# A change to a kernel

A Trainium2 kernel in raw Bass. Each change is traced through the code before it is run; then its result is given, and at the end why.

## The inputs

From the reference program:

~~~python
D_MODEL = 1024
BATCH = 1
SEQ = 256
DEPTH = 2
DEC_BATCH = 8
DEC_SEQ = 4
PAST_LEN = 2048
PAGE_SIZE = 128
D_MIX = D_MODEL
D_A = D_MIX // 4
D_B = D_MIX // 4
D_C = D_MIX // 4
D_D = D_MIX - D_A - D_B - D_C
CONV_A_W = 31
CONV_C_W = 3
CHUNK = 128
N_HEADS_B = 4
HD_B = D_B // N_HEADS_B
POOL_WINDOWS = (2, 4, 8, 16)
N_POOL_GROUPS = 4
POOL_GC = D_D // N_POOL_GROUPS
POOL_PAST = 15
D_IN = 2 * D_A + 2 * D_B + 3 * D_C + D_D
SPLIT_POINTS = (D_A, 2 * D_A, 2 * D_A + D_B, 2 * D_A + 2 * D_B, 2 * D_A + 2 * D_B + D_C,
                2 * D_A + 2 * D_B + 2 * D_C, 2 * D_A + 2 * D_B + 3 * D_C)
D_FF = (7 * D_MODEL) // 2
N_EXPERTS = 8
TOP_K = 2
MOE_BLOCK = 128
N_DENSE = (DEPTH + 1) // 2
N_MOE = DEPTH // 2
ALPHA = (2.0 * DEPTH) ** 0.25
BETA = (8.0 * DEPTH) ** -0.25
LN_EPS = 1e-5
kernel_name = "hymba_conv_gmlp_pool_deepnorm_decode"
~~~

The reference program's inputs, by name, type and shape:

~~~text
x_prompt: float32 [1, 256, 1024]
x_sample: float32 [8, 4, 1024]
state_conv_a: float32 [2, 8, 30, 256]
state_conv_c: float32 [2, 8, 2, 256]
state_pool_d: float32 [2, 8, 15, 256]
ln_in_g: float32 [1024]
ln_in_b: float32 [1024]
w_in: float32 [2, 1024, 2048]
conv_a_w: float32 [2, 31, 256]
conv_a_b: float32 [2, 256]
ln_a_g: float32 [2, 256]
ln_a_b: float32 [2, 256]
ln_v_g: float32 [2, 256]
ln_v_b: float32 [2, 256]
w_s: float32 [2, 4, 128, 128]
b_s: float32 [2, 4, 128]
conv_c_w: float32 [2, 3, 256]
w_pool: float32 [2, 4, 64, 64]
pool_scale: float32 [2, 256]
w_out: float32 [2, 1024, 1024]
ln_mix_g: float32 [2, 1024]
ln_mix_b: float32 [2, 1024]
w_ff_gate: float32 [1, 1024, 3584]
w_ff_up: float32 [1, 1024, 3584]
w_ff_down: float32 [1, 3584, 1024]
w_router: float32 [1, 1024, 8]
w_e_gate: float32 [1, 8, 1024, 3584]
w_e_up: float32 [1, 8, 1024, 3584]
w_e_down: float32 [1, 8, 3584, 1024]
ln_ffn_g: float32 [2, 1024]
ln_ffn_b: float32 [2, 1024]
~~~

## The kernel

This version passes the check below. Parts that the changes do not touch are left out, as marked.

~~~python
from contextlib import ExitStack
import numpy as np
import concourse.bass as bass
from concourse import mybir
ALU = mybir.AluOpType
ACT = mybir.ActivationFunctionType
AX_X = mybir.AxisListType.X
F32 = mybir.dt.float32
F32R = mybir.dt.float32r
I32 = mybir.dt.int32
U32 = mybir.dt.uint32
P = 128
DEPTH, D_MODEL, SEQ, DEC_BATCH, DEC_SEQ = 2, 1024, 256, 8, 4
N_SAMPLE = DEC_BATCH * DEC_SEQ
TOKENS = SEQ + N_SAMPLE
KB = D_MODEL // P
# ... lines 17 to 22 left out
D_FF, N_EXPERTS = 3584, 8
# ... lines 24 to 31 left out
SPLIT = 3
FPC = 2
CH = KB * FPC * P
GROUPS = FB // FPC
GC = 512
E_GROUPS = D_FF // GC
GB = GC // P
CPI = 6 * E_GROUPS
TABLED = N_EXPERTS - 2
assert CPI % SLOTS == 0 and CPI % SPLIT == 0
W = 128
# ... lines 43 to 55 left out
CST = [("ident", P), ("before", P), ("inv_count", MB * TOKENS), ("slot", W), ("rank8", N_EXPERTS),
# ... lines 57 to 59 left out
Z_BLOCKS = [2, 3, 0, 1, 6, 7, 4, 5, 14, 15, 12, 13, 8, 9, 10, 11]
# ... lines 61 to 65 left out
LN_AT = {n: sum(LN_BLOCKS[m] for m in LNS[:i]) for i, n in enumerate(LNS)}
DEFERRED = ["in", "mix0", "ffn0"]
OUT_AT = {n: sum(LN_BLOCKS[m] for m in LNS[:i] if m not in DEFERRED) for i, n in enumerate(LNS)}
# ... lines 69 to 71 left out
    at = 2 * KB + layer * VEC_LAYER
# ... lines 73 to 78 left out
    at = 0
# ... lines 80 to 84 left out
def build(nc, t_in, t_out):
    ctx = ExitStack()
    with ctx:
        def sb(name, shape, dt=F32):
            return ctx.enter_context(nc.sbuf_tensor(name, shape, dt))
        def sem(name):
            return ctx.enter_context(nc.semaphore(name))
        ring = [sb(f"ring{i}", [P, CH]) for i in range(SLOTS)]
        w_hi = [sb(f"w_hi{i}", [P, CH], F32R) for i in range(SPLIT)]
        w_lo = [sb(f"w_lo{i}", [P, CH], F32R) for i in range(SPLIT)]
# ... lines 95 to 117 left out
        assert odd_at + 2 * 4 * GB * W <= nc.sbuf_base
# ... lines 119 to 138 left out
        x_rows = nc.alloc_sbuf_tensor_at("x_rows", [P, 2, D_MODEL], F32, offset=h_at)
        r_tok = nc.alloc_sbuf_tensor_at("r_tok", [P, TT, D_MODEL], F32, offset=h_at + 2 * 4 * D_MODEL)
        token_rows = nc.dram_tensor("token_rows", [TT * P + TABLED * W, D_MODEL], F32, kind="Internal").ap()
        bank = [ctx.enter_context(nc.psum_tensor(f"bank{i}", [P, 512], F32)) for i in range(8)]
# ... lines 143 to 150 left out
        at = 0
        acc_a_w, at = part(work, at, MB, TC)
        sig_w, at = part(work, at, MB, TC)
        gv_w, at = part(work, at, MB, TC)
        gu_w, at = part(work, at, MB, TC)
        cc_w, at = part(work, at, MB, TC)
        acc_a, sig, gv, gu, cc = (v[:, :, 0:TOKENS] for v in (acc_a_w, sig_w, gv_w, gu_w, cc_w))
        vn, at = part(work, at, MB, TOKENS)
        sq_s, at = part(work, at, MB, TOKENS)
        acc_c, at = part(work, at, MB, LEN_C)
        sum_a, at = part(work, at, MB, LEN_D)
        sum_b, at = part(work, at, MB, LEN_D)
        v_tok, at = part(work, at, TT, MB * P)
        acc_p, at = part(work, at, MB, SEQ)
        last_prod, at = part(work, at, SEQ)
# ... lines 166 to 176 left out
        assert h_at + 2 * 4 * D_MODEL + 4 * TT * D_MODEL <= ext_at - 4 * (KB * TOKENS - OWN_AT)
# ... lines 178 to 187 left out
        at = 0
        gate_e, at = part(work, at, 2, GC)
# ... lines 190 to 196 left out
        h_tok_hi = over_work("h_tok_hi", [P, TT, D_MODEL])
        h_tok_lo = over_work("h_tok_lo", [P, TT, D_MODEL])
        sel = over_work("sel", [P, TT, 2 * W])
        at = 0
# ... lines 201 to 204 left out
        y_hi = [nc.alloc_sbuf_tensor_at(f"y_hi{e}", [P, KB, W], F32R, offset=o) for e, o in enumerate((ext_at, h_at))]
        y_lo = [nc.alloc_sbuf_tensor_at(f"y_lo{e}", [P, KB, W], F32R, offset=o + 4 * KB * W)
                for e, o in enumerate((ext_at, h_at))]
        y_rows = [nc.alloc_sbuf_tensor_at(f"y_rows{e}", [P, D_MODEL], F32, offset=ext_at + 4 * D_MODEL * e) for e in range(2)]
# ... lines 209 to 211 left out
        odd_hi = nc.alloc_sbuf_tensor_at("odd_hi", [P, GB * W], F32R, offset=odd_at)
        odd_lo = nc.alloc_sbuf_tensor_at("odd_lo", [P, GB * W], F32R, offset=odd_at + 4 * GB * W)
        a_hi = [v[:, 0:GB * W].rearrange("p (f n) -> p f n", f=GB) for v in (ad_hi, odd_hi)]
        a_lo = [v[:, 0:GB * W].rearrange("p (f n) -> p f n", f=GB) for v in (ad_lo, odd_lo)]
        bs_first = bs[:, 0, :, :].rearrange("p b t -> p (b t)")
        router_g, router_at = part(bs_first, 0, KB, N_EXPERTS)
        router_b, router_at = part(bs_first, router_at, KB, N_EXPERTS)
        router_sums, router_at = part(bs_first, router_at, 2, N_EXPERTS)
        two_halves, _ = part(bs_first, router_at, N_EXPERTS)
        at = OWN_AT
        slot_gate, at = part(ybuf, at, 2)
        item_pos, at = part(ybuf, at, TT, N_ITEMS)
        item_gate, at = part(ybuf, at, TT, N_ITEMS)
        logit, at = part(ybuf, at, TT, N_EXPERTS)
        logit_t, at = part(ybuf, at, TOKENS)
        key, at = part(ybuf, at, TT, N_EXPERTS)
        hot, at = part(ybuf, at, 2, TT, N_EXPERTS)
        hot1, hot2 = hot[:, 0, :, :], hot[:, 1, :, :]
        row_stats, at = part(ybuf, at, TT, 12)
        row_mean_var, at = part(ybuf, at, TT, 2)
        less_mean_rstd, at = part(ybuf, at, TT)
        logit_bias, at = part(ybuf, at, TT, N_EXPERTS)
        top_value, at = part(ybuf, at, TT, 8)
        top_index, at = part(ybuf, at, TT, 8)
        top_index = top_index.bitcast(U32)
        top_no, at = part(ybuf, at, TT, 2)
        chosen_wide, at = part(ybuf, at, 4 * N_EXPERTS)
        chosen = chosen_wide[:, 0:TT * N_EXPERTS].rearrange("p (t e) -> p t e", t=TT)
        cand_pos, at = part(ybuf, at, TT, CAND)
        cand_gate, at = part(ybuf, at, TT, CAND)
        col, at = part(ybuf, at, 8, TT)
        row_sum, at = part(ybuf, at, 2 * TT)
        less_mean, at = part(ybuf, at, TT)
        sq_sum, at = part(ybuf, at, TT)
        halves, at = part(ybuf, at, TT, 2)
        carrier, at = part(ybuf, at, 3 * TT)
        counts, at = part(ybuf, at, N_EXPERTS)
        is_extra, at = part(ybuf, at, CAND)
        extra_rank, at = part(ybuf, at, CAND)
        picked, at = part(ybuf, at, MAX_EXTRA, CAND)
        tmp, at = part(ybuf, at, max(MAX_EXTRA, CAND) * CAND)
        tab_f, at = part(ybuf, at, 1 + MAX_EXTRA)
        assert at <= KB * TOKENS
        def const(name, dims=None):
            a, n = cst_at(name)
            v = cst[:, a:a + n]
            return v.rearrange("p (a b) -> p a b", a=dims) if dims else v
        ident = const("ident")
        before = const("before")
        ring_in = [sem(f"ring_in{i}") for i in range(SLOTS)]
        x_in = [sem("x_in0"), sem("x_in1")]
        vec_in, cst_in, par_in = sem("vec_in"), sem("cst_in"), sem("par_in")
# ... lines 264 to 269 stand in the diff
        ln_ve, ln_rs, ln_xn, ln_out = sem("ln_ve"), sem("ln_rs"), sem("ln_xn"), sem("ln_out")
        h_scaled, h_done, sq_summed = sem("h_scaled"), sem("h_done"), sem("sq_summed")
        x_summed = sem("x_summed")
        ln_spread = sem("ln_spread")
        z_ready, z_act, z_dve = sem("z_ready"), sem("z_act"), sem("z_dve")
        z_scaled, rstd_ready = sem("z_scaled"), sem("rstd_ready")
        bias_hi, bias_lo, gate_scaled, up_scaled = sem("bias_hi"), sem("bias_lo"), sem("gate_scaled"), sem("up_scaled")
        conv_a, conv_c = sem("conv_a"), sem("conv_c")
        first_tap_a, first_tap_c = sem("first_tap_a"), sem("first_tap_c")
        side_prod, side_sum = sem("side_prod"), sem("side_sum")
        v_turned, v_tok_act = sem("v_turned"), sem("v_tok_act")
        mixed_b, b_sum, y_b = sem("mixed_b"), sem("b_sum"), sem("y_b")
        pool_sum, pooled, mapped_d, y_d = sem("pool_sum"), sem("pooled"), sem("mapped_d"), sem("y_d")
        w_out_done, ramp_done, wide_done = sem("w_out_done"), sem("ramp_done"), sem("wide_done")
        proj_ready, r_ready, r_summed = sem("proj_ready"), sem("r_ready"), sem("r_summed")
        gate_ready, up_ready, silu_done, act_done = (sem("gate_ready"), sem("up_ready"),
                                                     sem("silu_done"), sem("act_done"))
        down_chunk = sem("down_chunk")
        st_a, st_c, st_d, st_v, st_y = sem("st_a"), sem("st_c"), sem("st_d"), sem("st_v"), sem("st_y")
        router_set, bias_logits = sem("router_set"), sem("bias_logits")
        logits_ready, logits_out, logits_turned = sem("logits_ready"), sem("logits_out"), sem("logits_turned")
        r_turned, tok_stats, mix_var, mix_rstd = sem("r_turned"), sem("tok_stats"), sem("mix_var"), sem("mix_rstd")
        mean_rstd_ready, tok_full, x_full = sem("mean_rstd_ready"), sem("tok_full"), sem("x_full")
        gb_in, rows_scaled, top_diff = sem("gb_in"), sem("rows_scaled"), sem("top_diff")
        h_tok_hi_done, h_tok_lo_done = sem("h_tok_hi_done"), sem("h_tok_lo_done")
        pad_ready, r_start = sem("pad_ready"), sem("r_start")
        counts_out = sem("counts_out")
        r_hi_done, r_lo_done = sem("r_hi_done"), sem("r_lo_done")
        rows_staged, rows_out, row_sums = sem("rows_staged"), sem("rows_out"), sem("row_sums")
        row_num_set = sem("row_num_set")
        y_out, y_rows_out, token_row_ready = sem("y_out"), sem("y_rows_out"), sem("token_row_ready")
        y_rows_free = sem("y_rows_free")
        mix_rows_in = [sem(f"mix_rows_in{t}") for t in range(TT)]
        rows_mixed, y_turned, y_even, y_odd = sem("rows_mixed"), sem("y_turned"), sem("y_even"), sem("y_odd")
        less_mean_done, tok_sq, tok_var = sem("less_mean_done"), sem("tok_sq"), sem("tok_var")
        tok_rstd, tok_normed = sem("tok_rstd"), sem("tok_normed")
        slot_row_ready, x_rows_in = sem("slot_row_ready"), sem("x_rows_in")
        route, exp_done, chosen_ready, pos_ready = (sem("route"), sem("exp_done"),
                                                    sem("chosen_ready"), sem("pos_ready"))
        table_ready = sem("table_ready")
        chunk_done = sem("chunk_done")
        act_hi_done, act_lo_done = sem("act_hi_done"), sem("act_lo_done")
        in_hi_done, in_lo_done = sem("in_hi_done"), sem("in_lo_done")
        prods, summed_s = sem("prods"), sem("summed_s")
        pair_v, pair_v_sq, pair_a, pair_a_sq = sem("pair_v"), sem("pair_v_sq"), sem("pair_a"), sem("pair_a_sq")
        hi_done, lo_done = sem("hi_done"), sem("lo_done")
# ... lines 316 to 324 left out
        def samples_of(ext, b, past, lo, hi):
            return ext[:, b, past + SEQ:].rearrange("p (s l) -> p s l", s=DEC_BATCH)[:, :, lo:hi]
# ... lines 327 to 332 left out
        for layer in range(DEPTH):
            for j, c in enumerate(Z_CHUNKS):
                stream.append((t_in["w_in"][layer, 0, c], z_ready, 16 * layer + FPC * (j + 1)))
            for j, c in enumerate(OUT_CHUNKS):
# ... lines 337 to 352 left out
        CUT0 = len(split)
# ... lines 354 to 356 left out
        for g in range(E_GROUPS + 1):
            if g < E_GROUPS:
# ... lines 359 to 361 left out
        item_place = {c: p for p, c in enumerate(item_chunks)}
# ... lines 363 to 367 left out
        def before_split(p):
            return [(kind, g) for g in range(E_GROUPS) for kind, at in (
                ("silu", item_place["up", g, 1] + 2),
                ("act", item_place["up", g, 1] + 3),
                ("parts", item_place["gate", g + 1, 1] + 3 if g + 1 < E_GROUPS else CPI - 1),
# ... lines 373 to 389 left out
        def _(sp):
# ... lines 391 to 394 left out
            for c, (src, _, _) in enumerate(stream):
# ... lines 396 to 401 left out
                if c == 0:
                    sp.dma_start(ring[0][:, 0:CH // 2], src[:, 0:CH // 2]).then_inc(half_in, 16)
                    sp.dma_start(ring[0][:, CH // 2:CH], src[:, CH // 2:CH]).then_inc(ring_in[0], 16)
                    continue
# ... lines 406 to 408 left out
            sp.wait_ge(lo_done, CUT0)
            def load_item(i, expert):
                for p, (kind, g, half) in enumerate(item_chunks):
# ... lines 412 to 414 left out
                    sp.wait_ge(lo_done, i * CPI + CUT0 + p - SLOTS + 1)
# ... lines 416 to 437 left out
        def _(pe):
            mm = nc.tensor.matmul
            def keep_warm(b, n):
                for _ in range(n):
                    mm(bank[b][:, 384:512], ones[:, :], ones[:, :], start=True, stop=True)
            def token_sums(x):
                for t in range(TT):
                    rows = TILE_ROWS[t]
                    last = mm(bank[7][0:rows, 2 * t:2 * t + 2], x[:, t * P:t * P + rows], ones[:, 0:2],
                              start=True, stop=True)
                return last
            def ln_sums(name, x, sq, ready):
                n, nb = LNS.index(name), LN_BLOCKS[name]
                summed = name in SUMMED
                if summed:
                    use = SUMMED.index(name)
                    pe.wait_ge(r_summed, (KB - 1) * (use + 1))
                    mm(bank[MEAN_BANK[name]][:, 0:TOKENS], ones[:, :], r_sums[use], start=True, stop=False)
                left = [D_ORDER[7]] if name[:3] == "mix" else list(range(KB // 2, KB))
                for b in left if summed else range(KB // 2) if name == "in" else range(nb):
                    ready(b)
                    last = mm(bank[MEAN_BANK[name]][:, 0:TOKENS], ones[:, :], x[:, b, :],
                              start=(b == 0 and not summed), stop=(b == left[-1] if summed else b == nb - 1))
                if name == "in":
                    pe.wait_ge(x_summed, KB // 2 - 1)
                    last = mm(bank[MEAN_BANK[name]][:, 0:TOKENS], ones[:, :], sq[:, 0, :], start=False, stop=True)
# ... lines 464 to 481 left out
            def pair_sums(name, x, sq, pair, pair_sq, use):
                n = LNS.index(name)
                pe.wait_ge(pair, use)
                mm(bank[MEAN_BANK[name]][:, 0:TOKENS], ones[:, :], x, start=True, stop=True).then_inc(ln_mean, 1)
# ... lines 486 to 498 left out
            def w_parts(out, c, at, hi, lo, first, last):
                slot = cut_no(c) % SPLIT
                w1, w2 = w_hi[slot][:, at:at + P], w_lo[slot][:, at:at + P]
                for n, (w, x) in enumerate(((w1, hi), (w1, lo), (w2, hi))):
                    ins = mm(out, w, x, start=(first and n == 0), stop=(last and n == 2), skip_group_check=True)
                return ins
            def first_k(name, outs):
                pe.wait_ge(in_hi_done, in_cuts(name) + 1)
                for out, c, at in outs:
                    for n, w in enumerate((w_hi, w_lo)):
                        mm(out, w[cut_no(c) % SPLIT][:, at:at + P], x_hi[:, 0, 0:TC], start=(n == 0), stop=False,
                           skip_group_check=True)
                pe.wait_ge(in_lo_done, in_cuts(name) + 1)
                for out, c, at in outs:
                    mm(out, w_hi[cut_no(c) % SPLIT][:, at:at + P], x_lo[:, 0, 0:TC], start=False, stop=False,
                       skip_group_check=True)
            def z_first_chunk(c0, i, norm=None):
                c = c0 + i
                slot = cut_no(c) % SPLIT
                w_slots = {"hi": w_hi[slot], "lo": w_lo[slot]}
                x_parts = {"hi": x_hi, "lo": x_lo}
                order = (("hi", "hi"), ("lo", "hi"), ("hi", "lo")) if i == 0 else (("hi", "hi"), ("hi", "lo"), ("lo", "hi"))
                for turn, (w, x) in enumerate(order):
                    if w == "lo":
# ... lines 523 to 525 left out
                    elif turn == 0 and i == 0:
                        pe.wait_ge(half_hi, 1)
                    elif turn == 0:
                        pe.wait_ge(hi_done, cut_no(c) + 1)
                    for k in range(KB):
                        if i == 0 and turn == 0 and k == KB // 2:
                            pe.wait_ge(hi_done, 1)
                        if i == 0 and turn == 0:
                            pe.wait_ge(in_hi_done, in_cuts("in") + k + 1)
                        if i == 0 and x == "lo":
                            pe.wait_ge(in_lo_done, in_cuts("in") + k + 1)
                        for n in range(FPC * i, FPC * (i + 1)):
                            at = k * FPC * P + Z_BLOCKS[n] % FPC * P
                            last = mm(bank[n][:, 0:TC], w_slots[w][:, at:at + P], x_parts[x][:, k, 0:TC],
                                      start=(turn == 0 and k == 0), stop=(turn == 2 and k == KB - 1),
                                      skip_group_check=True)
                            if turn == 2 and k == KB - 1:
# ... lines 543 to 564 left out
            def z_block(layer, n, c0):
                if layer == 0 and n == 4:
                    c = c0 + n // FPC
                    slot, at = cut_no(c) % SPLIT, Z_BLOCKS[n] % FPC * P
                    for turn, (w, x) in enumerate(((w_hi, x_hi), (w_hi, x_lo), (w_lo, x_hi))):
                        pe.wait_ge(lo_done if turn == 2 else hi_done, cut_no(c) + 1)
                        for k in range(KB):
                            last = mm(bank[n][:, 0:TC], w[slot][:, k * FPC * P + at:k * FPC * P + at + P], x[:, k, 0:TC],
                                      start=(turn == 0 and k == 0), stop=(turn == 2 and k == KB - 1), skip_group_check=True)
# ... lines 574 to 584 left out
            def mixer(layer, c0, norm):
# ... lines 586 to 602 left out
                for b in range(MB):
                    pe.wait_ge(pooled, MB * layer + b + 1)
                    mm(bank[4 + b][:, 0:TOKENS], w_pool[:, layer, b, :], dd[:, b, :],
# ... lines 606 to 621 left out
                for b in range(MB):
                    for half in range(2):
                        head, lo = 2 * b + half, 64 * half
                        for t in range(2):
                            mm(bank[b][lo:lo + 64, t * P:(t + 1) * P], v_tok[:, t, head * 64:head * 64 + 64],
                               ws_t[:, layer, head, :], start=True, stop=True)
                        last = mm(bank[b][lo:lo + 64, SEQ:TOKENS], v_tok[0:N_SAMPLE, 2, head * 64:head * 64 + 64],
# ... lines 629 to 631 left out
                def project(d, j):
                    c = c1 + j
                    for kk in range(FPC):
                        k = Y_ORDER[j * FPC + kk]
                        at = kk * D_MODEL + d * P
                        last = mm(bank[(6 + d) % 8][:, 0:TOKENS], ring[c % SLOTS][:, at:at + P], y[:, k, :],
                                  start=(j == 0 and kk == 0), stop=(j == KB // FPC - 1 and kk == FPC - 1),
                                  skip_group_check=True)
# ... lines 640 to 651 left out
                for n, d in enumerate(EARLY):
                    project(d, 1)
                    if n == 4:
                        if layer:
                            pe.wait_ge(router_set, 4)
                            mm(bank[7][:, 300:316], ones[:, :], router_sums.rearrange("p a e -> p (a e)"), start=True,
# ... lines 658 to 660 left out
                for n, d in enumerate(EARLY):
# ... lines 662 to 678 left out
            def dense(c0, norm):
                first = [(which, f) for which in range(2) for f in range(FPC)]
                pe.wait_ge(lo_done, cut_no(c0) + 2)
                pe.wait_ge(bias_lo, DEFERRED.index("mix0") + 1)
                first_k("mix0", [(bank[2 * f + which][:, 0:TC], c0 + which, f * P) for which, f in first])
                for k in range(1, KB):
# ... lines 685 to 687 left out
                    for which, f in first:
# ... lines 689 to 706 left out
                def down(f, d):
                    at = f % 2 * TOKENS
                    return w_parts(bank[(6 + d) % 8][:, 0:TOKENS], c0 + f // FPC, f % FPC * D_MODEL + d * P,
# ... lines 710 to 746 left out
            for n, k in enumerate(D_ORDER):
                pe.wait_ge(r_hi_done, n + 1)
                mm(bank[1][0:2 * N_EXPERTS, 0:TOKENS], router_parts[:, k, :], x_hi[:, k, 0:TOKENS], start=(n == 0), stop=False,
                   skip_group_check=True)
            for n, k in enumerate(D_ORDER):
                pe.wait_ge(r_lo_done, n + 1)
                last = mm(bank[1][0:N_EXPERTS, 0:TOKENS], router_parts[:, k, 0:N_EXPERTS], x_lo[:, k, 0:TOKENS], start=False,
                          stop=(n == KB - 1), skip_group_check=True)
# ... lines 755 to 758 left out
            for t in range(TT):
                rows = TILE_ROWS[t]
                last = mm(bank[7][0:rows, 64 + t * 8:64 + t * 8 + 8], logit_t[0:2 * N_EXPERTS, t * P:t * P + rows],
# ... lines 762 to 765 left out
            mm(bank[7][:, 0:32], before[:, :], chosen_wide[:, 0:32], start=True, stop=False, skip_group_check=True)
            for t in range(1, TT + 1):
                last = mm(bank[7][:, 8 * t:32], ones[:, :], chosen_wide[:, 0:32 - 8 * t], start=False, stop=(t == TT),
                          skip_group_check=True)
# ... lines 770 to 773 left out
            def gather_first():
                pe.wait_ge(pad_ready, 2)
                for half in range(2):
                    for t in range(TT):
                        pe.wait_ge(h_tok_hi_done, TT * (half + 1))
                        if half == 0:
                            pe.wait_ge(sel_ready, t + 1)
                        for k in range(4 * half, 4 * half + 4):
                            if k == KB - 1 and t == 0:
                                pe.wait_ge(counts_out, 1)
                            mm(first_bank(k), h_tok_hi[:, t, k * P:(k + 1) * P], sel[:, t, :], start=(t == 0), stop=False,
                               skip_group_check=True)
                    for k in range(4 * half, 4 * half + 4):
                        for t in range(TT):
                            pe.wait_ge(h_tok_lo_done, TT * half + t + 1)
                            last = mm(first_bank(k), h_tok_lo[:, t, k * P:(k + 1) * P], sel[:, t, :], start=False,
                                      stop=(t == TT - 1), skip_group_check=True)
                        if k % 2:
                            last.then_inc(gathered, 1)
            def number_rows(p):
                pe.wait_ge(sel_ready, TT + p)
                pe.wait_ge(row_num_set, 1)
                for e in range(2):
                    for t in range(TT):
                        last = mm(bank[7][:, 300 + 2 * e:302 + 2 * e], sel[:, t, e * W:(e + 1) * W],
                                  row_num[:, t, :], start=(t == 0), stop=(t == TT - 1))
                last.then_inc(row_sums, 1)
            def turn_pair(p, q):
                pe.wait_ge(x_rows_in, 32 * p)
                for k in range(2 * q, 2 * q + 2):
                    for e in range(2):
                        at = k % 2 * 2 * W + e * W
                        last = nc.tensor.transpose(bank[2 + q % 2][:, at:at + W], x_rows[:, e, k * P:(k + 1) * P], ident)
                last.then_inc(gathered, 1)
            def gather_one(n):
                pe.wait_ge(sel_ready, TT + PAIRS + n - N_EXPERTS)
                for k in range(KB):
                    for t in range(TT):
                        for rows in (h_tok_hi, h_tok_lo):
                            last = mm(bank[4 + k // 4][:, k % 4 * W:(k % 4 + 1) * W],
                                      rows[:, t, k * P:(k + 1) * P], sel[:, t, 0:W],
                                      start=(t == 0 and rows is h_tok_hi), stop=(t == TT - 1 and rows is h_tok_lo))
                    if k % 4 == 3:
                        last.then_inc(gathered, 1)
            def parts(out, hi, lo, w_at, columns, first, last):
                slot = (CUT0 + w_at) % SPLIT
                for n, (x, w) in enumerate(((hi, w_hi), (hi, w_lo), (lo, w_hi))):
# ... lines 821 to 826 stand in the diff
            pe.sem_inc(less_mean_done, N_EXPERTS * TT)
            pe.sem_inc(scattered, (N_EXPERTS - 1) * PARTS)
            for s in (sel_w_ready, sel_turned, scat_ready):
# ... lines 830 to 836 stand in the diff
                    for half in range(2):
                        p = item_place[kind, g, half]
                        if kind == "gate" and g == 0:
                            pe.wait_ge(x_lo_done, x_from + (half + 1 if after == "one" else 2 * half + 2))
                        pe.wait_ge(lo_done, i * CPI + CUT0 + p + 1)
                        for k in range(KB // 2):
                            kk = half * (KB // 2) + k
                            last = parts(out, xs_hi[:, e, kk, :], xs_lo[:, e, kk, :], p, slice(k * GC, (k + 1) * GC),
                                         kk == 0, kk == KB - 1)
                        last.then_inc(chunk_done, 1)
                def turn(g):
                    pe.wait_ge(e_act, i * E_GROUPS + g + 1)
                    for f in range(GB):
                        last = nc.tensor.transpose(bank[6][:, f * W:(f + 1) * W], gate_e[:, g % 2, f * P:(f + 1) * P],
                                                   ident)
                    last.then_inc(a_turned, 1)
                def down(g, half):
# ... lines 854 to 866 stand in the diff
                hidden("gate", 0)
                if not tabled:
                    pe.wait_ge(sel_w_ready, i + 1)
                    for t in range(TT):
                        rows = TILE_ROWS[t]
                        last = nc.tensor.transpose(bank[7][:, t * P:t * P + rows], sel_w[0:rows, t, :],
                                                   ident[0:rows, 0:rows])
                    last.then_inc(sel_turned, 1)
                hidden("up", 0)
                for g in range(1, E_GROUPS):
                    if g >= 2:
                        pe.wait_ge(e_act, i * E_GROUPS + g - 1)
                    hidden("gate", g)
                    if g == 3 and after == "pair":
                        number_rows(x_next)
                    turn(g - 1)
                    hidden("up", g)
                    down(g - 1, 0)
                    if g == E_GROUPS - 1:
                        turn(g)
                    down(g - 1, 1)
                if after == "pair":
                    turn_pair(x_next, 0)
                    turn_pair(x_next, 1)
                down(E_GROUPS - 1, 0)
                if after == "pair":
                    for q in (2, 3):
                        pe.wait_ge(x_lo_done, 4 * x_next + q - 1)
                        turn_pair(x_next, q)
                down(E_GROUPS - 1, 1)
                if after != "one":
                    return
                pe.wait_ge(scat_ready, i + 1)
                pe.wait_ge(y_lo_done, i * 2)
                for q in range(2):
                    for n, (t, half) in enumerate(SCATTERED):
                        rows = TILE_ROWS[t]
                        if q:
                            pe.wait_ge(y_lo_done, i * 2 + half + 1)
                        out, to = bank[SCATTER_BANKS[n]][0:rows, :], scat[q][:, t * P:t * P + rows]
                        mm(out, to, y_hi[q][:, 4 * half:4 * half + 4, :], start=(q == 0), stop=False, skip_group_check=True)
                        last = mm(out, to, y_lo[q][:, 4 * half:4 * half + 4, :], start=False, stop=(q == 1),
                                  skip_group_check=True)
                        if q:
                            last.then_inc(scattered, 1)
# ... lines 912 to 918 stand in the diff
            n_items = pe.value_load(table[0:1, 0:1], min_val=N_EXPERTS, max_val=N_EXPERTS + MAX_EXTRA)
            with pe.Fori(N_EXPERTS - 1, n_items) as i:
                item(i, 1, 2 * i, "one")
            for t in range(TT):
                rows = TILE_ROWS[t]
                pe.wait_ge(tok_normed, t + 1)
                for k in range(KB):
                    last = nc.tensor.transpose(bank[k][:, t * P:t * P + rows], r_tok[0:rows, t, k * P:(k + 1) * P],
                                               ident[0:rows, 0:rows])
                    if t == TT - 1:
                        last.then_inc(y_turned, 1)
        @block.scalar
        def _(act):
            A = nc.scalar.activation
            def v_at(name, layer, b):
                a = vec_at(name, layer) + b
                return vec[:, a:a + 1]
            def ln_squares(name, x, sq):
                for b in range(LN_BLOCKS[name]):
                    act.wait_ge(ln_xc, LN_AT[name] + b + 1)
                    A(sq[:, b, :], x[:, b, :], ACT.Square).then_inc(ln_sq, 1)
            def ln_gain(name, x, out, g, bias, func=ACT.Identity):
                for b in range(LN_BLOCKS[name]):
                    act.wait_ge(ln_xn, OUT_AT[name] + b + 1)
                    A(out[:, b, :], x[:, b, :], func, scale=vec[:, g + b:g + b + 1],
                      bias=vec[:, bias + b:bias + b + 1]).then_inc(ln_out, 1)
            def z_out(layer, n, func, *outs):
                act.wait_ge(z_scaled, 16 * layer + n + 1)
                z, bias = z_to[n][:, 0:TOKENS], z_to[n][:, TOKENS:TOKENS + 1]
                if len(outs) == 1:
                    last = A(outs[0], z, func, bias=bias)
                else:
                    A(outs[0], z[:, 0:SEQ], func, bias=bias)
                    last = A(outs[1], sample_cols(z), func, bias=bias)
                last.then_inc(z_act, 1)
            def cut(c):
                if c >= START:
                    item_arrived(act, 0, c - START)
                else:
                    arrived(act, c)
                n = cut_no(c)
                if n >= SPLIT:
                    before_it = split[n - SPLIT]
                    act.wait_ge(stream[before_it][1], stream[before_it][2])
                A(w_hi[n % SPLIT][:, :], ring[c % SLOTS][:, :], ACT.Copy).then_inc(hi_done, 1)
            def bias_parts(bias):
                A(x_hi[:, :, TOKENS:TOKENS + 1], vec[:, bias:bias + KB].unsqueeze(2), ACT.Copy).then_inc(bias_hi, 1)
            def scaled_hi(name, x, g, first=0, last=KB):
                for b in range(first, last):
# ... lines 968 to 974 left out
            def mixer(layer, c0):
# ... lines 976 to 986 left out
                def sample_prods(first, last):
                    act.wait_ge(past_a, 64 * (layer + 1))
                    for tap in range(first, last):
                        for b in range(MB):
                            src, out = samples_of(ext_a, b, PAST_A, tap, tap + DEC_SEQ), prod_s[layer][b][:, :, :, tap]
                            w = v_at("conv_a_w", layer, tap * MB + b)
                            if tap == 0:
                                ins = A(out, src, ACT.Identity, scale=w, bias=v_at("conv_a_b", layer, b))
                            else:
                                ins = A(out, src, ACT.Copy, scale=w)
                            if tap == TAPS_A - 1:
                                ins.then_inc(prods, 1)
# ... lines 999 to 1061 left out
            A(w_hi[0][:, 0:CH // 2], ring[0][:, 0:CH // 2], ACT.Copy).then_inc(half_hi, 1)
# ... lines 1063 to 1105 left out
            for n, d in enumerate(D_ORDER):
# ... lines 1107 to 1110 left out
            for n, (t, half) in enumerate(TURNS):
# ... lines 1112 to 1147 left out
            def table_result(i):
                act.wait_ge(chunk_done, i * CPI + SPLIT + CPI)
# ... lines 1150 to 1152 left out
            def item(i, e, after, x_next=None, n_items=None, tabled=False, held=False):
                for p in range(CPI + 1):
                    for kind, g in before_split(p):
                        if kind == "silu":
                            act.wait_ge(chunk_done, i * CPI + SPLIT + item_place["gate", g, 1] + 1)
                            if g >= 2:
                                act.wait_ge(a_turned, i * E_GROUPS + g - 1)
                            A(gate_e[:, g % 2, :], bank[2 * (g % 2)][:, :], ACT.Silu).then_inc(e_silu, 1)
                        if kind == "parts":
                            act.wait_ge(a_turned, i * E_GROUPS + g + 1)
                            A(a_hi[g % 2], bank[6][:, :].rearrange("p (f n) -> p f n", f=GB),
                              ACT.Copy).then_inc(a_hi_done, 1)
                    if CUT_AHEAD <= p < CPI:
                        item_arrived(act, i, p)
                        act.wait_ge(chunk_done, i * CPI + p + 1)
                        A(w_hi[(CUT0 + p) % SPLIT][:, :], ring[(START + p) % SLOTS][:, :], ACT.Copy).then_inc(hi_done, 1)
                        if held and p == CUT_AHEAD:
                            table_result(i - 1)
                if after == "pair":
                    pair_hi(x_next, 0)
                    pair_hi(x_next, 1)
                def cut_next():
                    for p in range(CUT_AHEAD):
                        item_arrived(act, i + 1, p)
                        act.wait_ge(chunk_done, i * CPI + CPI + p + 1)
                        A(w_hi[(CUT0 + p) % SPLIT][:, :], ring[(START + p) % SLOTS][:, :], ACT.Copy).then_inc(hi_done, 1)
                if n_items is None:
                    cut_next()
                if after == "pair":
                    pair_hi(x_next, 2)
                    pair_hi(x_next, 3)
                if tabled:
                    return
                act.wait_ge(chunk_done, i * CPI + SPLIT + CPI)
                act.wait_ge(scat_ready, i + 1)
                act.wait_ge(rows_mixed, 6 if e else 4)
                for half in range(2):
                    A(y_hi[e][:, 4 * half:4 * half + 4, :], bank[4 + half][:, :].rearrange("p (k n) -> p k n", k=4),
                      ACT.Copy, scale=slot_gate[:, e:e + 1]).then_inc(y_hi_done, 1)
                if n_items is not None:
                    with act.If(i < n_items - 1):
                        cut_next()
                        tokens_full(i + 1, 0)
                        tokens_full(i + 1, 1)
            for j in range(PAIRS - 1):
                item(2 * j, 0, "hold", tabled=True, held=j > 0)
                item(2 * j + 1, 1, "pair", j + 1, tabled=True, held=True)
            item(N_EXPERTS - 2, 0, "hold", held=True)
            act.wait_ge(table_ready, 1)
            n_items = act.value_load(table[0:1, 0:1], min_val=N_EXPERTS, max_val=N_EXPERTS + MAX_EXTRA)
            with act.Fori(N_EXPERTS - 1, n_items) as i:
                item(i, 1, "one", None, n_items)
            for t in range(TT):
                rows = TILE_ROWS[t]
                act.wait_ge(less_mean_done, n_items * TT + t + 1)
                A(ring[t][0:rows, 0:D_MODEL], r_tok[0:rows, t, :], ACT.Square, bias=less_mean[0:rows, t:t + 1],
# ... lines 1209 to 1214 left out
        def _(dve):
# ... lines 1216 to 1219 left out
            def centre_block(name, x, b):
                n = D_MODEL if LN_BLOCKS[name] == KB else MB * P
# ... lines 1222 to 1227 left out
            def cut(c):
# ... lines 1229 to 1232 left out
                V.tensor_tensor(w_lo[n % SPLIT][:, :], ring[c % SLOTS][:, :], w_hi[n % SPLIT][:, :].bitcast(F32),
# ... lines 1234 to 1255 left out
            def normalise(name, x, first=0, last=KB):
                for b in range(first, last):
# ... lines 1258 to 1280 left out
            def residual(use, before, order=range(KB), summed=None):
                dve.wait_ge(h_done, KB * (DEFERRED.index(before) + 1))
                r_sum = None if summed is None else r_sums[use]
                for n, d in enumerate(order):
# ... lines 1285 to 1295 left out
            def mixer(layer, c0):
# ... lines 1297 to 1398 left out
                def taps(first, last):
                    for tap in range(first, last):
# ... lines 1401 to 1512 left out
            for n, v in enumerate((router_b, router_g)):
# ... lines 1514 to 1585 left out
            def step(ins):
                steps[0] += 1
                ins.then_inc(route, 1)
# ... lines 1589 to 1592 left out
            def row_part(n):
                t, half = TURNS[n]
                rows, columns = slice(0, TILE_ROWS[t]), slice(half * 512, (half + 1) * 512)
# ... lines 1596 to 1640 left out
            def select(*columns):
                for e, column in enumerate(columns):
                    for t in range(TT):
                        rows = TILE_ROWS[t]
                        last = V.tensor_scalar(sel[0:rows, t, e * W:(e + 1) * W], const("slot")[0:rows, :],
                                               item_pos[0:rows, t, column], None, ALU.is_equal)
                last.then_inc(sel_ready, 1)
            def select_half(p, e):
                column = 2 * p + e
                for t in range(TT):
                    rows = TILE_ROWS[t]
                    last = V.tensor_scalar(sel[0:rows, t, e * W:(e + 1) * W], const("slot")[0:rows, :],
# ... lines 1653 to 1655 left out
            for t in range(TT):
                V.tensor_tensor(sel[:, t, :].rearrange("p (e n) -> p e n", e=2),
                                const("slot").unsqueeze(1).broadcast_to([P, 2, W]),
# ... lines 1659 to 1710 left out
                step(V.tensor_tensor(square, const("earlier", CAND),
                                     is_extra[:, :].unsqueeze(1).broadcast_to([P, CAND, CAND]), ALU.mult))
# ... lines 1713 to 1797 left out
            def item(i, e, after, x_next=None, n_items=None, beside=iter(()), tabled=False):
                n_scat = i if after == "one" else N_EXPERTS - 1
                if not tabled:
                    for t in range(TT):
                        rows = TILE_ROWS[t]
                        last = V.tensor_scalar(sel_w[0:rows, t, :], const("slot")[0:rows, :],
# ... lines 1804 to 1806 left out
                for p in range(CPI + 1):
                    for kind, g in before_split(p):
                        if kind == "act":
                            dve.wait_ge(e_silu, i * E_GROUPS + g + 1)
                            dve.wait_ge(chunk_done, i * CPI + SPLIT + item_place["up", g, 1] + 1)
                            V.tensor_tensor(gate_e[:, g % 2, :], gate_e[:, g % 2, :], bank[2 * (g % 2) + 1][:, :],
                                            ALU.mult).then_inc(e_act, 1)
                            if g == 0 and not tabled:
# ... lines 1815 to 1817 left out
                            if g == 3 and after == "pair":
                                dve.wait_ge(row_sums, x_next)
                                V.tensor_scalar(slot_row[:, :], bank[7][:, 300:304:2], float(TOKENS), None,
                                                ALU.add).then_inc(slot_row_ready, 1)
                            if g == 3 and after == "one":
                                select(bass.ds(i + 1, 1))
                        if kind == "parts":
                            dve.wait_ge(a_hi_done, i * E_GROUPS + g + 1)
                            V.tensor_tensor(a_lo[g % 2], bank[6][:, :].rearrange("p (f n) -> p f n", f=GB),
                                            a_hi[g % 2].bitcast(F32), ALU.subtract).then_inc(a_lo_done, 1)
                    if CUT_AHEAD <= p < CPI:
                        dve.wait_ge(hi_done, i * CPI + CUT0 + p + 1)
                        V.tensor_tensor(w_lo[(CUT0 + p) % SPLIT][:, :], ring[(START + p) % SLOTS][:, :],
                                        w_hi[(CUT0 + p) % SPLIT][:, :].bitcast(F32), ALU.subtract).then_inc(lo_done, 1)
                        if after == "pair" and p in SELECT_AT:
                            select_half(x_next, SELECT_AT.index(p))
                        if after == "hold" and not tabled:
                            if p in MIX_AT:
                                mix(MIX_AT.index(p))
                        if tabled and (i == 0 or p % 2):
                            next(beside, None)
                if after == "pair":
                    pair_lo(x_next, 0)
                    pair_lo(x_next, 1)
                def cut_next():
                    for p in range(CUT_AHEAD):
                        dve.wait_ge(hi_done, i * CPI + CPI + CUT0 + p + 1)
                        V.tensor_tensor(w_lo[(CUT0 + p) % SPLIT][:, :], ring[(START + p) % SLOTS][:, :],
                                        w_hi[(CUT0 + p) % SPLIT][:, :].bitcast(F32), ALU.subtract).then_inc(lo_done, 1)
                if n_items is None:
                    cut_next()
                if after == "pair":
                    pair_lo(x_next, 2)
                    pair_lo(x_next, 3)
                if tabled:
# ... lines 1853 to 1860 left out
                if after == "hold":
                    return
                dve.wait_ge(rows_mixed, 6)
                for n, (t, half) in enumerate(SCATTERED):
# ... lines 1865 to 1871 left out
                    if half:
                        dve.wait_ge(added, (n_scat + 1) * PARTS + n + 1)
                        V.memset(carrier[:, 2 * TT + t:2 * TT + t + 1], 0.0)
                        V.tensor_tensor_reduce(out=halves[0:rows, t, :], in0=row_sum[0:rows, 2 * t:2 * t + 2],
                                               in1=minus_half[0:rows, 0:2], scale=2.0 / D_MODEL, scalar=0.0, op0=ALU.mult,
# ... lines 1877 to 1884 left out
            for j in range(PAIRS - 1):
                item(2 * j, 0, "hold", beside=beside, tabled=True)
                item(2 * j + 1, 1, "pair", j + 1, beside=beside, tabled=True)
            for _ in beside:
                pass
            item(N_EXPERTS - 2, 0, "hold")
            dve.wait_ge(table_ready, 1)
            n_items = dve.value_load(table[0:1, 0:1], min_val=N_EXPERTS, max_val=N_EXPERTS + MAX_EXTRA)
            with dve.Fori(N_EXPERTS - 1, n_items) as i:
                item(i, 1, "one", None, n_items)
            def spread_of(t):
                rows = TILE_ROWS[t]
                dve.wait_ge(tok_sq, t + 1)
                V.tensor_scalar(var_tok[0:rows, t:t + 1], sq_sum[0:rows, t:t + 1], 1.0 / D_MODEL, LN_EPS, ALU.mult,
# ... lines 1899 to 1915 left out
        def _(pool):
# ... lines 1917 to 1924 left out
            G.tensor_copy(w_hi[0][:, CH // 2:CH], ring[0][:, CH // 2:CH]).then_inc(hi_done, 1)
            def load_past(layer):
                for ext, past, src, done in ((ext_a, PAST_A, "past_a", past_a), (ext_c, PAST_C, "past_c", past_c),
                                             (ext_d, POOL_PAST, "past_d", past_d)):
                    for b in range(MB):
                        v = samples_of(ext, b, past, 0, past)
                        s = t_in[src][layer, b * P:(b + 1) * P]
                        for half in range(2):
                            lo = 4 * half
                            G.dma_start(v[:, lo:lo + 4, :], s[:, lo:lo + 4, :]).then_inc(done, 16)
# ... lines 1935 to 1937 left out
            for layer in range(DEPTH):
                for half in range(2):
                    lo = 64 * half
                    G.dma_start(w_pool[lo:lo + 64, layer, :, lo:lo + 64],
# ... lines 1942 to 1959 left out
            for layer in range(DEPTH):
# ... lines 1961 to 1988 left out
                if layer + 1 == DEPTH:
# ... lines 1990 to 1993 left out
                    for n, d in enumerate(D_ORDER):
# ... lines 1995 to 2010 left out
                    pool.sem_inc(y_rows_free, 2)
# ... lines 2012 to 2015 left out
                    for i in range(TABLED):
# ... lines 2017 to 2025 left out
                        pool.sem_inc(y_rows_free, 1)
# ... lines 2027 to 2045 left out
_OUTS = {"y_t": (D_MODEL, TOKENS), "conv_a_p": (DEPTH, MB * P, PAST_A), "conv_a_s": (DEPTH, MB * P, DEC_BATCH, PAST_A),
# ... lines 2047 to 2055 left out
def constants():
# ... lines 2057 to 2062 left out
    c["slot"] = np.tile(np.arange(W), (P, 1))
# ... lines 2064 to 2068 left out
    c["earlier"] = np.tile(np.tril(np.ones((CAND, CAND)), -1).reshape(-1), (P, 1))
# ... lines 2070 to 2072 left out
def kernel(**inputs):
# ... lines 2074 to 2077 left out
    rows = np.concatenate([x["x_prompt"].reshape(SEQ, D_MODEL), x["x_sample"].reshape(N_SAMPLE, D_MODEL)])
# ... lines 2079 to 2092 left out
    for name in ("w_in", "w_ff_gate", "w_ff_up"):
        arrays[name] = blocks(x[name], D_MODEL, FPC * P)
    for name in ("w_e_gate", "w_e_up"):
        arrays[name] = blocks(x[name], D_MODEL // 2, GC)
    for name in ("w_out", "w_ff_down", "w_e_down"):
        arrays[name] = blocks(x[name], FPC * P, D_MODEL)
# ... lines 2099 to 2105 left out
    y_prompt = y[:SEQ].reshape(1, SEQ, D_MODEL)
    y_sample = y[SEQ:].reshape(DEC_BATCH, DEC_SEQ, D_MODEL)
# ... lines 2108 to 2115 left out
~~~

## The check

Each version is built for the chip and then run in the instruction-level simulator with its race detector on. The run must end, and the outputs must be finite and agree with the reference within bounds. A version can fail by a data race, a semaphore race, a deadlock, NaN or inf, wrong values, a read of memory that it has not written, or a refusal by the build. The simulator fills memory that was never written with NaN and refuses most reads of bytes that still belong to an earlier tile.

## Change 1, to the kernel above

~~~diff
--- before.py
+++ after.py
@@ -264,6 +264,7 @@
         w_pool_in = sem("w_pool_in")
         past_a, past_c, past_d = sem("past_a"), sem("past_c"), sem("past_d")
         ones_ready, setup = sem("ones_ready"), sem("setup")
+        rows_added = sem("rows_added")
         half_in, half_hi = sem("half_in"), sem("half_hi")
         pool_set = sem("pool_set")
         ln_mean, ln_xc, ln_sq, ln_var = sem("ln_mean"), sem("ln_xc"), sem("ln_sq"), sem("ln_var")
@@ -821,6 +822,25 @@
                     ins = mm(out, x, w[slot][:, columns], start=(first and n == 0), stop=(last and n == 2),
                              skip_group_check=True)
                 return ins
+            half_sums = [0]
+            def down_by_rows(g, half, p, first, last):
+                slot = (CUT0 + p) % SPLIT
+                for turn in range(2):
+                    for f in range(GB // 2):
+                        ff = half * (GB // 2) + f
+                        for n, (x, w) in enumerate(((a_hi, w_hi), (a_hi, w_lo), (a_lo, w_hi))):
+                            for d in range(2):
+                                rows, at = slice(64 * (d ^ turn), 64 * (d ^ turn) + 64), f * D_MODEL + d * 512
+                                ins = mm(bank[4 + d][:, :], x[g % 2][rows, ff, :], w[slot][rows, at:at + 512],
+                                         start=(first and turn == f == n == 0),
+                                         stop=(last and turn == f == 1 and n == 2), skip_group_check=True)
+                    if turn == 0 or not last:
+                        half_sums[0] += 1
+                        ins.then_inc(rows_added, 1)
+                        pe.wait_ge(rows_added, half_sums[0])
+                if not last:
+                    pe.sem_inc(chunk_done, 1)
+                return ins
             gather_first()
             pe.sem_inc(chunk_done, SPLIT)
             pe.sem_inc(added, N_EXPERTS * PARTS)
@@ -830,7 +850,7 @@
                 pe.sem_inc(s, TABLED)
             for s in (y_hi_done, y_lo_done):
                 pe.sem_inc(s, 2 * TABLED)
-            def item(i, e, x_from, after, x_next=None, tabled=False):
+            def item(i, e, x_from, after, x_next=None, tabled=False, half_rows=False):
                 n_scat = i if after == "one" else N_EXPERTS - 1
                 def hidden(kind, g):
                     out = bank[2 * (g % 2) + (kind == "up")][:, 0:GC]
@@ -854,13 +874,19 @@
                     p = item_place["down", g, half]
                     pe.wait_ge(a_lo_done, i * E_GROUPS + g + 1)
                     pe.wait_ge(lo_done, i * CPI + CUT0 + p + 1)
+                    if half_rows:
+                        stop = g == E_GROUPS - 1 and half == 1
+                        last = down_by_rows(g, half, p, g == 0 and half == 0, stop)
+                        if stop:
+                            last.then_inc(chunk_done, 1)
+                        return
                     for f in range(GB // 2):
                         ff = half * (GB // 2) + f
+                        first, stop = g == 0 and ff == 0, g == E_GROUPS - 1 and ff == GB - 1
                         for d in range(2):
                             at = f * D_MODEL + d * 512
                             last = parts(bank[4 + d][:, :], a_hi[g % 2][:, ff, :], a_lo[g % 2][:, ff, :], p,
-                                         slice(at, at + 512), g == 0 and ff == 0,
-                                         g == E_GROUPS - 1 and ff == GB - 1)
+                                         slice(at, at + 512), first, stop)
                     last.then_inc(chunk_done, 1)
                 if not tabled:
                     pe.wait_ge(added, (n_scat + 1) * PARTS)
@@ -912,7 +938,7 @@
                 pe.wait_ge(y_lo_done, i * 2 + 2)
                 gather_one(i + 1)
             for j in range(PAIRS - 1):
-                item(2 * j, 0, 4 * j, "hold", tabled=True)
+                item(2 * j, 0, 4 * j, "hold", tabled=True, half_rows=j == 0)
                 item(2 * j + 1, 1, 4 * j, "pair", j + 1, tabled=True)
             item(N_EXPERTS - 2, 0, 4 * (PAIRS - 1), "hold")
             pe.wait_ge(table_ready, 1)
~~~

### Trace

1. The diff, hunk by hunk.
   - A new semaphore, `rows_added`.
   - A new PE helper, `down_by_rows`, with the counter `half_sums`. It writes banks 4 and 5, reads `a_hi`, `a_lo`, `w_hi`, `w_lo` by 64-row halves, and touches `rows_added` and `chunk_done`.
   - `item` gains the flag `half_rows`.
   - `down` branches to the helper when the flag is set. The other branch only names `first` and `stop`.
   - Only `item(0, ...)`, with j == 0, sets the flag.

2. Ordinary branch. `first` is `g == 0 and ff == 0` and `stop` is `g == E_GROUPS - 1 and ff == GB - 1`, exactly the expressions passed before. The later `last.then_inc(chunk_done, 1)` stands. Every other item is unchanged.

3. Operands. GB = 512/128 = 4, so f runs 0..1 and ff = 2·half + f runs 0..3. The stationary operand is `x[g % 2][rows, ff, :]`, 64 rows by W = 128. The moving operand is `w[slot][rows, at:at + 512]`. The largest `at` is 1·1024 + 512 = 1536, ending at 2048 = CH = 8·2·128. Output is 128 partitions by 512 fp32, one bank. Both inputs use the same `rows`, starting at 0 or 64, which are legal row positions. Dtypes are the same F32R pairs that `parts` uses. The bytes are those `down` already waits for through `a_lo_done` and `lo_done`, and both waits stand before the branch.

4. Does the sum cover every product once? Turn 0: d = 0 takes rows 0–63 into bank 4; d = 1 takes rows 64–127 into bank 5. Turn 1: d ^ turn swaps them. Each bank gets both halves, two f values and three products, so 12 matmuls of half contraction replace 6 of full. Coverage is complete; only the fp32 addition order changes.

5. Start and stop flags. `turn == f == n == 0` chains to all three being zero; with `first` it holds at g = 0, half = 0, once for d = 0 and once for d = 1. Each bank is therefore started once. The output covers all four quadrants, so the written-bits of the whole bank clear. Turn 1 has start=False and adds to turn 0's sum. `stop` needs turn = f = 1 and n = 2 in the last call, the final matmul on each bank. No partial sum is dropped.

6. Can two row tiles meet in one bank? The Trainium skill's PSUM page says different row tiles must not access the same bank at the same time, and that software must order them. Inside a turn, bank 4 sees one row half and bank 5 the other, so neighbouring matmuls may overlap but hit different banks. At the turn's change the row halves swap banks. That is the place to test: the last matmul of turn 0 is d = 1, f = 1, n = 2; it carries `rows_added`, and `pe.wait_ge(rows_added, half_sums[0])` follows.

7. That increment sits on a bank 5 matmul. Does it also cover the bank 4 matmul issued just before, on the other row tile? The Trainium skill's TensorE page states that matmuls start and complete in program order, also across packed tiles, so that one increment on the last tile's matmul is sound. Turn 1's first write to bank 4 from rows 64–127 thus follows the completion of bank 4's writes from rows 0–63. The bank 5 swap is covered directly.

8. Across calls. At the end of a call that is not last, turn 1 also increments and waits, so the next call's turn 0, which swaps back, starts with both banks idle. In between come hidden matmuls in banks 0–3 and transposes in bank 6. After the very last turn there is no wait; the next write to banks 4 and 5 is item 1's full-row `down(0, 0)`.

9. Is that full-row write ordered after the reader as well as the writer? ACT runs item 1 with held=True; after cutting p == CUT_AHEAD it calls `table_result(0)`, which waits `chunk_done` ≥ SPLIT + CPI. Later cuts come behind it, and PE's later `lo_done` waits depend on those cuts. Item 0's last `chunk_done` sits on its final matmul, so both banks are complete before the read. A full-row matmul also follows the half-row ones in program order, with many hidden matmuls between. The remaining lines of `table_result` are left out, and the change does not touch them.

10. Counts of `rows_added`. There are 14 calls. Thirteen add 2 and the last adds 1: 27. Waits run 1, 2, ..., 27, each directly behind its increment. First call: 1, 2; a middle call, the seventh: 13, 14; last: 27. Only PE increments, with nothing clearing, so no wait can be met by a different increment. Nor can it hang, since the increment belongs to the matmul just issued.

11. Counts of `chunk_done`. A call that is not last does `pe.sem_inc(chunk_done, 1)`; the last uses `last.then_inc`. One per chunk, 14 in all, in the old places, so CPI = 42 still holds.

12. Could the sequencer's `sem_inc` fire early, freeing a weight slot still being read? The PSUM page warns that sequencer instructions do not wait for matmuls to complete. Here the preceding `wait_ge(rows_added, ...)` requires the call's final matmul to be complete, and through it all earlier ones, including hidden matmuls that carry their own `chunk_done`. Increments therefore land in order and ACT's overwrite of `w_hi` is safe.

13. Reuse of `a_hi[g % 2]`. ACT rewrites it for g + 2 after `a_turned`, which comes from `turn(g + 2)`, issued after both `down(g, ...)` calls. At the end, `turn(6)` follows both halves of `down(4)`. The order holds.

14. One `then_inc` per matmul: in the last call, turn 1's final instruction skips `rows_added` and gets only `chunk_done`. One semaphore is added; the printed declarations come to roughly 130 outside the ring, out of the 256 on the core, of which some are reserved.

15. Forecast. The riskiest new access is turn 1's write to bank 4 from the other row half. It is closed by `ins.then_inc(rows_added, 1)` with its wait and in-order matmul completion. The remaining doubt is how the checker credits that completion order across row tiles. A pass is expected.

Verdict before the run: it passes the check (chance of passing: 84 in 100).

### Result

The version passed the check. It also gave the right result on a Trainium2 chip.

## Why change 1 passed

A near version failed with a data race:

~~~text
PsumBankConflict: PSUM bank conflict (core 0): PE WRITE(bank4) and the earlier PE WRITE(bank4) both use PSUM bank 4, partitions 0-31, and nothing orders them: the earlier instruction is PE instruction #3252 and engine PE is only synchronized with PE instructions through #3227. PSUM collision: two Tensor Engine matmuls from different row tiles (stationary operands at SBUF partitions 0 and 64, tiling mode 64x128) write the same PSUM bank quadrant (partitions 0-127 and 0-127) without ordering. The PE array runs different row tiles of one tiling mode concurrently; on trn2 this is NRT error 1004 (PSUM_COLLISION) at 4 or more fp32 columns per matmul and silently wrong sums at 1-2 columns.
[cut]
~~~

From that version to this one:

~~~diff
--- before.py
+++ after.py
@@ -265,4 +265,5 @@
         past_a, past_c, past_d = sem("past_a"), sem("past_c"), sem("past_d")
         ones_ready, setup = sem("ones_ready"), sem("setup")
+        rows_added = sem("rows_added")
         half_in, half_hi = sem("half_in"), sem("half_hi")
         pool_set = sem("pool_set")
@@ -822,13 +823,22 @@
                              skip_group_check=True)
                 return ins
-            def down_by_rows(hi, lo, w_at, at, first, last):
-                slot = (CUT0 + w_at) % SPLIT
-                for n, (x, w) in enumerate(((hi, w_hi), (hi, w_lo), (lo, w_hi))):
-                    for turn in range(2):
-                        for d in range(2):
-                            rows = slice(64 * (d ^ turn), 64 * (d ^ turn) + 64)
-                            ins = mm(bank[4 + d][:, :], x[rows, :], w[slot][rows, at + 512 * d:at + 512 * d + 512],
-                                     start=(first and n == 0 and turn == 0), stop=(last and n == 2 and turn == 1),
-                                     skip_group_check=True)
+            half_sums = [0]
+            def down_by_rows(g, half, p, first, last):
+                slot = (CUT0 + p) % SPLIT
+                for turn in range(2):
+                    for f in range(GB // 2):
+                        ff = half * (GB // 2) + f
+                        for n, (x, w) in enumerate(((a_hi, w_hi), (a_hi, w_lo), (a_lo, w_hi))):
+                            for d in range(2):
+                                rows, at = slice(64 * (d ^ turn), 64 * (d ^ turn) + 64), f * D_MODEL + d * 512
+                                ins = mm(bank[4 + d][:, :], x[g % 2][rows, ff, :], w[slot][rows, at:at + 512],
+                                         start=(first and turn == f == n == 0),
+                                         stop=(last and turn == f == 1 and n == 2), skip_group_check=True)
+                    if turn == 0 or not last:
+                        half_sums[0] += 1
+                        ins.then_inc(rows_added, 1)
+                        pe.wait_ge(rows_added, half_sums[0])
+                if not last:
+                    pe.sem_inc(chunk_done, 1)
                 return ins
             gather_first()
@@ -865,10 +875,13 @@
                     pe.wait_ge(a_lo_done, i * E_GROUPS + g + 1)
                     pe.wait_ge(lo_done, i * CPI + CUT0 + p + 1)
+                    if half_rows:
+                        stop = g == E_GROUPS - 1 and half == 1
+                        last = down_by_rows(g, half, p, g == 0 and half == 0, stop)
+                        if stop:
+                            last.then_inc(chunk_done, 1)
+                        return
                     for f in range(GB // 2):
                         ff = half * (GB // 2) + f
                         first, stop = g == 0 and ff == 0, g == E_GROUPS - 1 and ff == GB - 1
-                        if half_rows:
-                            last = down_by_rows(a_hi[g % 2][:, ff, :], a_lo[g % 2][:, ff, :], p, f * D_MODEL, first, stop)
-                            continue
                         for d in range(2):
                             at = f * D_MODEL + d * 512
~~~

The weak spot is the change of turn. Bank 4 goes from stationary rows 0–63 to rows 64–127 and bank 5 goes the other way, and different row tiles may not write one PSUM bank at once (the Trainium skill's PSUM page, and the message).

Within a turn each bank sees one row half. At its end `ins.then_inc(rows_added, 1)` sits on the last matmul, on bank 5, and `pe.wait_ge(rows_added, half_sums[0])` holds PE. The Trainium skill's TensorE page says matmuls complete in program order, so that increment also covers the earlier bank 4 writes. The same pair after turn 1 guards the next call; the very last call has none, since item 1's full-row writes follow only after many other waits.

The near version had `for turn in range(2)` inside the `n` loop with no semaphore. Its third matmul wrote bank 4 from rows 64–127, two matmuls after rows 0–63 had. The message names exactly this: bank 4, stationary partitions 0 and 64, PE synchronized only through #3227 while the earlier write is #3252. Which two source matmuls these are is not printed; in that code a bank's row half changes only where `turn` changes, so they belong to different turns.

The new loop moves `turn` outermost and adds the waits. The passing version also ran correctly on a chip; no chip run of the near one is shown.

The trace in hindsight. The forecast was right. Steps 6 and 7 decided it: they found the row-half swap and closed it with `rows_added` and in-order matmul completion.

Step 8 is false in "In between come hidden matmuls in banks 0–3 and transposes in bank 6". `down(g - 1, 0)` and `down(g - 1, 1)` follow each other directly, except for `turn(g)` at g = 6, and the last two calls of item 0 also follow directly; the waits alone order those. Its conclusion stands.

The other counts hold: 14 calls, 27 increments, CPI = 42, `table_result(0)` at SPLIT + 42. Step 14's total leaves out undisplayed declarations. The result settles step 15's doubt: the checker credits one increment on bank 5 for bank 4.

To carry over. When matmuls with half-height stationary operands swap row halves between PSUM banks, check that every swap, inside a call and between calls, has ahead of it a PE wait that covers the completion of the last matmul before it (here an increment on that matmul itself), or an explicit drain.
